# A change to a kernel

A Trainium2 kernel in raw Bass. Each change is traced through the code before it is run; then its result is given, and at the end why.

## The inputs

From the reference program:

~~~python
D_MODEL = 1024
BATCH = 1
SEQ = 256
DEPTH = 1
DEC_BATCH = 8
DEC_SEQ = 1
PAST_LEN = 1024
PAGE_SIZE = 128
N_HEADS = 16
N_KV_HEADS = 2
HEAD_DIM = 64
GROUP = N_HEADS // N_KV_HEADS
WINDOW = 128
ATTN_W = N_HEADS * HEAD_DIM
KV_W = N_KV_HEADS * HEAD_DIM
D_RNN = 1280
N_RNN_BLOCKS = 10
RNN_BLOCK = D_RNN // N_RNN_BLOCKS
CONV_W = 4
LRU_C = 8.0
N_EXPERTS = 32
TOP_K = 4
D_FF = 1024
SWIGLU_LIMIT = 7.0
SWIGLU_ALPHA = 1.702
MOE_BLOCK = 128
LN_EPS = 1e-5
DEEPNORM_ALPHA = (2 * DEPTH) ** 0.25
DEEPNORM_BETA = (8 * DEPTH) ** -0.25
PROJ_SPLITS = [ATTN_W, KV_W, KV_W, D_RNN, D_RNN, D_MODEL, D_MODEL]
PROJ_W = sum(PROJ_SPLITS)
kernel_name = "hybrid_swa_rglru_moe_deepnorm_step"
~~~

The reference program's inputs, by name, type and shape:

~~~text
x_prompt: float32 [1, 256, 1024]
x_sample: float32 [8, 1, 1024]
cache_k: float32 [1, 8, 128, 2, 64]
cache_v: float32 [1, 8, 128, 2, 64]
state_conv: float32 [1, 8, 3, 1280]
state_h: float32 [1, 8, 1280]
w_in: float32 [1, 1024, 5888]
attn_sinks: float32 [1, 16]
conv_w: float32 [1, 4, 1280]
conv_b: float32 [1, 1280]
rg_wa: float32 [1, 10, 128, 128]
rg_ba: float32 [1, 1280]
rg_wx: float32 [1, 10, 128, 128]
rg_bx: float32 [1, 1280]
rg_lambda: float32 [1, 1280]
w_attn_out: float32 [1, 1024, 1024]
w_rnn_out: float32 [1, 1280, 1024]
w_out: float32 [1, 1024, 1024]
ln1_g: float32 [1, 1024]
ln1_b: float32 [1, 1024]
w_router: float32 [1, 1024, 32]
b_router: float32 [1, 32]
w_up: float32 [1, 32, 1024, 2048]
b_up: float32 [1, 32, 2048]
w_down: float32 [1, 32, 1024, 1024]
b_down: float32 [1, 32, 1024]
ln2_g: float32 [1, 1024]
ln2_b: float32 [1, 1024]
~~~

## The kernel

This version passes the check below. Parts that the changes do not touch are left out, as marked.

~~~python
from contextlib import ExitStack
import numpy as np
import concourse.bass as bass
from concourse import mybir
F32 = mybir.dt.float32
F32R = mybir.dt.float32r
I32 = mybir.dt.int32
ALU = mybir.AluOpType
ACT = mybir.ActivationFunctionType
AX = mybir.AxisListType
P = 128
D = 1024
SEQ, DECB = 256, 8
T = SEQ + DECB
KD = D // P
TILES = [(0, 128), (128, 128), (256, 8)]
NH, NKV, HD = 16, 2, 64
# ... lines 18 to 20 left out
DR = 1280
RT = DR // P
CONV = 4
NE, TOPK, DFF = 32, 4, 1024
FT = 2 * DFF // P
LIMIT, SALPHA = 7.0, 1.702
ALPHA = 2.0 ** 0.25
EPS = 1e-5
PROJ = D + 2 * KVW + 2 * DR + 2 * D
CAP = 64
# ... lines 31 to 37 left out
RING = 6
SLOT = 2048
# ... lines 40 to 44 left out
C_ID, C_STACK, C_TRI, C_IOTA, C_DIST = 0, 128, 192, 320, 448
# ... lines 46 to 49 left out
C_W = C_EIDX + 1
# ... lines 51 to 58 left out
    for blk in range(2):
# ... lines 60 to 70 left out
def plan():
# ... lines 72 to 75 left out
    chunks, tiles = [], []
# ... lines 77 to 85 left out
    for name, what in (("r", "wa"), ("i", "wx")):
        chunks.append((what, 0))
# ... lines 88 to 104 stand in the diff
    chunks += [("wout", 2 * i) for i in range(4)] + [("ln1", 0), ("bup", 0)]
    return chunks, tiles, order, n_tiles_chunks
def build(nc, a):
    chunks, tiles, order, NPC = plan()
# ... lines 109 to 114 stand in the diff
    with ExitStack() as whole:
        def sb(name, shape, dt=F32, scope=whole):
            return scope.enter_context(nc.sbuf_tensor(name, shape, dt))
        def sem(name):
            return whole.enter_context(nc.semaphore(name))
        bank = [whole.enter_context(nc.psum_tensor(f"bank{i}", [P, 512], F32)) for i in range(8)]
        const = sb("const", [P, C_W])
        ident = const[:, C_ID:C_ID + P]
        stack = const[:, C_STACK:C_STACK + CAP]
        iota = const[:, C_IOTA:C_IOTA + P]
        raw = sb("raw", [P, RING, SLOT])
        xtok = sb("xtok", [P, 3, D])
# ... lines 127 to 133 left out
        stats = sb("stats", [P, 3, 12])
        mv = sb("mv", [P, 3, 2])
        sd = sb("sd", [P, 3])
        rstd = sb("rstd", [P, 3])
        warm = sb("warm", [P, 1])
        epsc = sb("epsc", [P, 1])
        early = ExitStack()
        xT = sb("xT", [P, KD, T], scope=early)
        first = ExitStack()
        parr = sb("parr", [80, P], scope=first)
        statr = sb("statr", [32, DR], scope=first)
# ... lines 145 to 149 left out
        stat = sb("stat", [P, RT, 32], scope=early)
        sink = sb("sink", [P, NH], scope=early)
        sinkc = sb("sinkc", [NH, 1], scope=early)
        wr = sb("wr", [P, KD, NE], scope=early)
        brb = sb("brb", [P, NE], scope=early)
# ... lines 155 to 165 left out
        otok = sb("otok", [P, 2, D], scope=early)
        oT = qT
        kc = sb("kc", [P, DECB, KVW], scope=early)
        vc = sb("vc", [P, DECB, KVW], scope=early)
        xrp = sb("xrp", [P, RT, T], scope=early)
        xrs = sb("xrs", [P, RT, DECB], scope=early)
        xc = sb("xc", [P, RT, T], scope=early)
        yr = sb("yr", [P, RT, T], scope=early)
        rg = sb("rg", [P, RT, T], scope=early)
        ig = sb("ig", [P, RT, T], scope=early)
        ga = sb("ga", [P, KD, T], scope=early)
        gb = sb("gb", [P, KD, T], scope=early)
        sg = sb("sg", [P, RT, T], scope=early)
        den = xrp
        hrec = xc
        sgf = sg[:, :, :].rearrange("p a b -> p (a b)")
        kcT = sgf[:, 0:1024].rearrange("p (b k) -> p b k", b=DECB)
        slog = sgf[0:NH, 1024:2048].rearrange("p (b k) -> p b k", b=DECB)
        qz = sgf[:, 2048:2176].rearrange("p (b h) -> p b h", b=DECB)
        pTs = sgf[:, 2176:2304].rearrange("p (b h) -> p b h", b=DECB)
# ... lines 186 to 192 stand in the diff
        rsm = rgf[:, 888:900].rearrange("p (i t) -> p i t", i=4)
        posmT = rgf[0:NE, 900:900 + T]
# ... lines 195 to 206 left out
        xh = sb("xh", [P, 3, D], F32R, scope=late)
        xl = sb("xl", [P, 3, D], F32R, scope=late)
        ysb = sb("ysb", [P, D], scope=late)
        gt = sb("gt", [P, T], scope=late)
        onehot = sb("onehot", [P, 3, 3 * CAP], F32R, scope=late)
# ... lines 212 to 216 left out
        yT = sb("yT", [P, KD, T], scope=late)
        late.close()
        s_const = sem("s_const")
        s_x = sem("s_x")
        s_par = sem("s_par")
# ... lines 222 to 224 left out
        s_bd = sem("s_bd")
# ... lines 226 to 229 left out
        x_turned = sem("x_turned")
        xT_ready = sem("xT_ready")
        par_turned = sem("par_turned")
        par_ready = sem("par_ready")
        tile_done = sem("tile_done")
        tile_evac = sem("tile_evac")
# ... lines 236 to 248 left out
        o_norm = sem("o_norm")
        o_turned = sem("o_turned")
        oT_ready = sem("oT_ready")
        conv_ready = sem("conv_ready")
        lam_in = sem("lam_in")
        lam_exp = sem("lam_exp")
        lam_ready = sem("lam_ready")
        gates_done = sem("gates_done")
        tanh_done = sem("tanh_done")
        ratio_ready = sem("ratio_ready")
        root_done = sem("root_done")
        decay_done = sem("decay_done")
        gelu_done = sem("gelu_done")
        y_rnn_ready = sem("y_rnn_ready")
        s_kt = sem("s_kt")
        s_kte = sem("s_kte")
        s_qz = sem("s_qz")
# ... lines 266 to 272 left out
        s_os = sem("s_os")
# ... lines 274 to 276 left out
        mix_done = sem("mix_done")
        pack_ready = sem("pack_ready")
        pack_turned = sem("pack_turned")
        rows_ready = sem("rows_ready")
        var_ready = sem("var_ready")
        sd_ready = sem("sd_ready")
        x1_ready = sem("x1_ready")
        x1_turned = sem("x1_turned")
        x1T_ready = sem("x1T_ready")
        logits_done = sem("logits_done")
# ... lines 287 to 306 left out
        xh_ready = sem("xh_ready")
        xl_ready = sem("xl_ready")
# ... lines 309 to 323 left out
        y_cleared = sem("y_cleared")
        final_done = sem("final_done")
        var2_ready = sem("var2_ready")
        sd2_ready = sem("sd2_ready")
        ln2_loaded = sem("ln2_loaded")
        fin_ready = sem("fin_ready")
        def slot(c):
            return raw[:, c % RING, :]
# ... lines 332 to 334 left out
        def chunk_ready(e, c):
            e.wait_ge(loaded[c % RING], 16 * loads(c))
        def low_ready(e, i, b):
            if i in ON_POOL:
# ... lines 339 to 344 stand in the diff
        block = whole.enter_context(nc.Block())
        @block.sync
        def _(sp):
# ... lines 348 to 353 left out
            def used(c):
                if c < NPC:
                    sp.wait_ge(tile_done, max(n for n in range(NT1) if tiles[n][2] == c) + 1)
                elif c < CH_RO:
                    sp.wait_ge(out_done, 2 * (c - CH_AO) + 2)
# ... lines 359 to 369 stand in the diff
                if kind == "win":
                    pieces = [(slot(c).rearrange("p (k n) -> p k n", k=KD), win[:, :, at0:at0 + 256])]
# ... lines 372 to 427 left out
        def _(pool):
# ... lines 429 to 448 left out
            with pool.Fori(0, blocks) as b:
                for i in ON_POOL:
                    pool.wait_ge(hi_ready, b * 12 + (i + 1))
                    pool.tensor_tensor(lo[:, i % SPLITS, :], slot(NCH + i), hi[:, i % SPLITS, :].bitcast(F32),
# ... lines 453 to 462 stand in the diff
                    else a[name][0].rearrange("(t p) -> t p", p=P)
                n = 40 if name == "conv_w" else RT
                act.dma_start(parr[r0:r0 + n, :], src).then_inc(s_par, 16)
                r0 += n
            act.dma_start(statr[0:24, :], a["state_conv"][0].rearrange("b j c -> (b j) c")).then_inc(s_par, 16)
            act.dma_start(statr[24:32, :], a["state_h"][0]).then_inc(s_par, 16)
# ... lines 469 to 472 left out
            act.dma_start(vc[0:P - 1, :, :], a["cache_v"][0, :, 1:WIN].rearrange("b w g d -> w b (g d)"))\
# ... lines 474 to 492 stand in the diff
                    last = act.activation(lg[:, h % 2, blk, :], lg[:, h % 2, blk, :], ACT.Exp,
                                          bias=negm[:, blk, h:h + 1], accum_out=rsum[:, blk, h:h + 1])
                last.then_inc(probs_ready, 1)
            for what, n in order:
                if what == "tile":
                    name, idx, _, _ = tiles[n]
# ... lines 499 to 507 left out
                    elif name in ("r", "i"):
# ... lines 509 to 511 left out
                        ins = act.activation((rg if name == "r" else ig)[:, idx, :], ps, ACT.Identity,
                                             bias=par[:, col:col + 1])
                    else:
# ... lines 515 to 520 stand in the diff
                    act.activation(ktok[:, :], bank[6][:, 256:384], ACT.Copy).then_inc(kv_ready, 1)
                    act.activation(kv8[:, :, :], bank[7][0:DECB, 0:256].rearrange("p (b n) -> p b n", b=2), ACT.Copy)\
                        .then_inc(kv_ready, 1)
                elif what == "step":
                    h = n - 1
                    if 0 <= h < NH:
# ... lines 527 to 529 left out
                        act.activation(pT[:, h % 2, :], bank[6][:, 0:384], ACT.Copy).then_inc(pT_ready, 1)
                    h = n - 2
                    if 0 <= h < NH:
                        act.wait_ge(pv_done, h + 1)
                        act.activation(otok[:, :, h * HD:(h + 1) * HD],
                                       bank[7][:, (h % 4) * P:(h % 4 + 1) * P].rearrange("p (b n) -> p b n", b=2),
                                       ACT.Copy).then_inc(o_ready, 1)
                    if n < NH:
                        exps(n)
# ... lines 539 to 544 stand in the diff
                            act.wait_ge(s_kt, j + 1)
# ... lines 546 to 548 left out
                    elif n == 1:
                        act.wait_ge(s_sm, 1)
                        act.activation(slog, slog, ACT.Exp).then_inc(s_ex, 1)
                        act.activation(srow[:, 1, :], srow[:, 1, :], ACT.Exp).then_inc(s_ex, 1)
                    elif n == 2:
# ... lines 554 to 599 stand in the diff
                    ins = act.activation(gx[:, h * 512:(h + 1) * 512], bank[6 + h][:, :], ACT.Copy)
# ... lines 601 to 616 left out
            with act.Fori(0, blocks) as b:
# ... lines 618 to 654 left out
                sigmoid(3)
# ... lines 656 to 683 stand in the diff
                if h == 0:
                    pe.wait_ge(kz_ready, 1)
                    pe.wait_ge(tile_evac, 10)
# ... lines 687 to 712 left out
            for what, n in order:
                if what == "tile":
# ... lines 715 to 718 left out
                    if n >= 4:
                        pe.wait_ge(tile_evac, n - 3)
                    if name in ("r", "i"):
                        pe.wait_ge(conv_ready, idx + 1 if name == "r" else RT)
                        last = pe.matmul(bank[n % 4][:, 0:T], slot(c)[:, idx * P:(idx + 1) * P], xc[:, idx, :],
                                         start=True, stop=True)
                    else:
                        w = slot(c).rearrange("p (k n) -> p k n", k=KD)
                        for k in range(KD):
# ... lines 728 to 733 stand in the diff
                    for blk in range(2):
                        pe.transpose(bank[6][:, blk * P:(blk + 1) * P], vT[:, blk * P:(blk + 1) * P], ident)
                    pe.transpose(bank[6][:, 256:384], kT[:, P:2 * P], ident)
                    pe.transpose(bank[7][0:DECB, 0:P], kT[:, SEQ:T], ident)
                    pe.transpose(bank[7][0:DECB, P:2 * P], vT[:, SEQ:T], ident).then_inc(kv_turned, 1)
                elif what == "step":
# ... lines 740 to 743 left out
                    if 0 <= n - 1 < NH:
# ... lines 745 to 750 stand in the diff
                        pe.wait_ge(scores_taken, NH)
# ... lines 752 to 755 left out
                    elif n == 1:
                        pe.wait_ge(s_kte, 2)
                        pe.wait_ge(s_qz, 1)
                        pe.wait_ge(o_ready, NH)
# ... lines 760 to 768 left out
                    else:
                        pe.wait_ge(s_pte, 1)
                        for b in range(DECB):
# ... lines 772 to 785 stand in the diff
                    pe.wait_ge(tile_evac, NT1)
                else:
                    pe.wait_ge(out_evac, m - 3)
                if m < 8:
                    c, half = CH_AO + m // 2, m % 2
                    w, src, kk = slot(c).rearrange("p (k n) -> p k n", k=KD), oT, KD
                else:
                    c, half = CH_RO + m - 8, 0
                    w, src, kk = slot(c)[:, 0:DR].rearrange("p (k n) -> p k n", k=RT), yr, RT
                    pe.wait_ge(y_rnn_ready, 1)
# ... lines 796 to 800 left out
            pe.wait_ge(pack_ready, 1)
            pe.wait_ge(oT_ready, 4)
            for g, (n0, n1) in enumerate(((0, 4), (4, 8), (8, 10))):
# ... lines 804 to 831 stand in the diff
                for u in range(t):
# ... lines 833 to 886 left out
            pe.wait_ge(xh_ready, 3)
            pe.wait_ge(xl_ready, 3)
            gather(0)
            gather(1)
# ... lines 891 to 897 stand in the diff
                    if j >= 2 and half == 0:
# ... lines 899 to 980 left out
        def _(dve):
            steps = [0]
            def link(ins):
                steps[0] += 1
                ins.then_inc(v, 1)
                dve.wait_ge(v, steps[0])
# ... lines 987 to 1033 left out
            def conv(n):
# ... lines 1035 to 1041 left out
                for j in range(1, CONV):
# ... lines 1043 to 1045 left out
                    ins = dve.scalar_tensor_tensor(out=os_, in0=src, scalar=w(j), in1=os_, op0=ALU.mult, op1=ALU.add)
                    if j < CONV - 1:
# ... lines 1048 to 1053 stand in the diff
                    if n < RT:
                        conv(n)
                elif what == "sample" and n == 0:
# ... lines 1057 to 1061 left out
                    last.then_inc(s_qz, 1)
# ... lines 1063 to 1082 left out
                elif what == "sample" and n == 3:
                    dve.wait_ge(s_pv, 1)
                    ps = bank[5][:, 0:P].rearrange("p (b h) -> p b h", b=DECB)
                    for g in range(2):
                        for q in range(2):
# ... lines 1088 to 1093 stand in the diff
                    dve.tensor_tensor(esk[:, :, :], negm[:, :, :],
                                      sink[:, :].unsqueeze(1).broadcast_to([P, 2, NH]), ALU.add).then_inc(den_in, 1)
# ... lines 1096 to 1098 left out
                    dve.wait_ge(o_ready, NH)
                    for blk in range(2):
# ... lines 1101 to 1125 stand in the diff
                ps = bank[m % 4][:, 0:T]
                if m < 8:
                    dve.tensor_tensor(ga[:, m, :], ga[:, m, :], ps, ALU.mult).then_inc(out_evac, 1)
                else:
                    f = m - 8
# ... lines 1131 to 1162 stand in the diff
                link(dve.tensor_scalar(R(0, t, n), l, v4, None, ALU.is_gt))
                link(dve.tensor_reduce(rsm[0:n, 1, t:t + 1], R(0, t, n), AX.X, ALU.add))
                link(dve.tensor_scalar(rsm[0:n, 1, t:t + 1], rsm[0:n, 1, t:t + 1], -1.0, float(TOPK),
                                       ALU.mult, ALU.add))
                link(dve.tensor_tensor_scan(R(2, t, n), ones[0:n, 0:NE], R(1, t, n), 0.0, ALU.mult, ALU.add))
# ... lines 1168 to 1173 stand in the diff
                link(dve.tensor_tensor(R(5, t, n), R(5, t, n), R(4, t, n), ALU.mult))
                link(dve.tensor_reduce(rsm[0:n, 2, t:t + 1], R(5, t, n), AX.X, ALU.add))
# ... lines 1176 to 1202 left out
            dve.memset(negj[:, 0:NE], 0.0)
# ... lines 1204 to 1209 stand in the diff
            dve.wait_ge(table_done, 1)
# ... lines 1211 to 1213 left out
            for half in range(2):
                dst = bup[:, :, :].rearrange("p (j h f) n -> p j h f n", j=NG, h=2)[:, :, half, :, :]
                dve.tensor_scalar(dst, bank[5 + half][:, 0:8 * NB].rearrange("p (j f n) -> p j f n", j=NG, f=2),
# ... lines 1217 to 1228 stand in the diff
                ins.then_inc(done, 1)
            def gates(col, done):
# ... lines 1231 to 1233 left out
                ins.then_inc(done, 1)
            def add(d, count):
# ... lines 1236 to 1238 left out
            one_hot(bass.ds(1, 1), onehot_ready)
# ... lines 1240 to 1249 stand in the diff
                    inner[0] += 1
                    ins.then_inc(vm, 1)
                    dve.wait_ge(vm, b * CHAIN + inner[0])
                def split(i):
                    dve.wait_ge(hi_ready, b * 12 + (i + 1))
                    dve.tensor_tensor(lo[:, i % SPLITS, :], slot(NCH + i), hi[:, i % SPLITS, :].bitcast(F32),
                                      ALU.subtract).then_inc(lo_ready, 1)
# ... lines 1257 to 1307 left out
            dve.wait_ge(gated_turned, blocks + 1)
# ... lines 1309 to 1318 stand in the diff
OUTS = [("o_yp", (1, SEQ, D)), ("o_ys", (DECB, 1, D)), ("o_kp", (1, 1, WIN, NKV, HD)), ("o_vp", (1, 1, WIN, NKV, HD)),
# ... lines 1320 to 1335 left out
~~~

## The check

Each version is built for the chip and then run in the instruction-level simulator with its race detector on. The run must end, and the outputs must be finite and agree with the reference within bounds. A version can fail by a data race, a semaphore race, a deadlock, NaN or inf, wrong values, a read of memory that it has not written, or a refusal by the build. The simulator fills memory that was never written with NaN and refuses most reads of bytes that still belong to an earlier tile.

## Change 1, to the kernel above

~~~diff
--- before.py
+++ after.py
@@ -88,17 +88,19 @@
         tiles.extend((name, n, len(chunks) - 1, 0) for n in range(RT))
     section("ga", off_ga, D)
     section("gb", off_gb, D)
+    placed = {("yr", 8): ("sample", 0), ("yr", 9): ("sample", 1), ("i", 9): ("sample", 2), ("ga", 0): ("sample", 3),
+              ("ga", 1): ("gate", 0), ("ga", 3): ("oturn", 0), ("ga", 5): ("gate", 1)}
     order = []
     step = 0
     for n, (name, idx, _, _) in enumerate(tiles):
         order.append(("tile", n))
-        if n == 3:
-            order.append(("kvturn", 0))
-        if name == "yr" or (name in ("ga", "gb") and step < NH + 2):
+        if n in (3, 5):
+            order.append(("parturn", 0) if n == 3 else ("kvturn", 0))
+        if name in ("xr", "yr") and step < NH + 2:
             order.append(("step", step))
             step += 1
-        if name == "gb" and idx in (2, 3, 5, 7):
-            order.append(("sample", (2, 3, 5, 7).index(idx)))
+        if (name, idx) in placed:
+            order.append(placed[name, idx])
     assert step == NH + 2
     n_tiles_chunks = len(chunks)
     chunks += [("wao", 256 * i) for i in range(4)] + [("wro", P * i) for i in range(8)]
@@ -109,6 +111,7 @@
     NCH = len(chunks)
     CH_AO, CH_RO, CH_OUT, CH_LN, CH_BUP = NPC, NPC + 4, NPC + 12, NPC + 16, NPC + 17
     NT1 = len(tiles)
+    N_GATES = max(n for n in range(NT1) if tiles[n][0] == "i") + 1
     def flat(name):
         ap = a[name]
         return ap[0]
@@ -186,7 +189,7 @@
         srow = sb("srow", [NH, 4, DECB], scope=early)
         pack = sb("pack", [P, RT, 20], scope=early)
         lamt = sb("lamt", [P, 8, RT], scope=early)
-        rgf = rg[:, :, :].rearrange("p a b -> p (a b)")
+        rgf = sgf[:, 1024:RT * T]
         rt = rgf[:, 0:768].rearrange("p (i t e) -> p i t e", i=8, t=3)
         lgt = rgf[:, 768:864].rearrange("p (t e) -> p t e", t=3)
         m8 = rgf[:, 864:888].rearrange("p (t e) -> p t e", t=3)
@@ -339,6 +342,8 @@
                 e.wait_ge(lo_pool_ready, b * len(ON_POOL) + (ON_POOL.index(i) + 1))
             else:
                 e.wait_ge(lo_ready, b * len(ON_DVE) + (ON_DVE.index(i) + 1))
+        TURN_TO = (0, 1, 6, 7, 0)
+        LOGITS = (5, 4, 1)
         CBANK = (6, 7)
         LOADED0 = [16 * loads(NCH + i) for i in range(12)]
         PER_BLOCK = [16 * (loads(NCH + i + 12) - loads(NCH + i)) for i in range(12)]
@@ -359,11 +364,15 @@
                 elif c < CH_OUT:
                     sp.wait_ge(out_done, 8 + c - CH_RO + 1)
                 elif c < CH_LN:
-                    sp.wait_ge(mix_done, c - CH_OUT + 1)
+                    sp.wait_ge(mix_done, 3)
                 elif c == CH_LN:
                     sp.wait_ge(x1_ready, 3)
                 else:
                     sp.wait_ge(table_done, 1)
+            sp.dma_start(const[:, :], a["consts"]).then_inc(s_const, 16)
+            for t in range(2):
+                sp.dma_start(xtok[:, t, :], a["x_prompt"][0, t * P:(t + 1) * P, :]).then_inc(s_x, 16)
+            sp.dma_start(xtok[0:DECB, 2, :], a["x_sample"][:, 0, :]).then_inc(s_x, 16)
             for c, (kind, at0) in enumerate(chunks):
                 if c >= RING:
                     used(c - RING)
@@ -453,10 +462,6 @@
                                        ALU.subtract).then_inc(lo_pool_ready, 1)
         @block.scalar
         def _(act):
-            act.dma_start(const[:, :], a["consts"]).then_inc(s_const, 16)
-            for t in range(2):
-                act.dma_start(xtok[:, t, :], a["x_prompt"][0, t * P:(t + 1) * P, :]).then_inc(s_x, 16)
-            act.dma_start(xtok[0:DECB, 2, :], a["x_sample"][:, 0, :]).then_inc(s_x, 16)
             r0 = 0
             for name in ("conv_w", "conv_b", "rg_ba", "rg_bx", "rg_lambda"):
                 src = a[name][0].rearrange("j (t p) -> (j t) p", p=P) if name == "conv_w" \
@@ -474,19 +479,17 @@
                 .then_inc(s_cache, 16)
             act.dma_start(wr[:, :, :], flat("w_router").rearrange("(k p) e -> p k e", p=P)).then_inc(s_bd, 16)
             act.dma_start(brb[:, :], a["b_router"].partition_broadcast(P)).then_inc(s_bd, 16)
-            def turned_x(ready, done):
-                for g in range(5):
-                    act.wait_ge(ready, g + 1)
-                    if g < 4:
-                        t, d0 = g // 2, 4 * (g % 2)
-                        act.activation(xT[:, d0:d0 + 4, t * P:(t + 1) * P],
-                                       bank[g][:, :].rearrange("p (d n) -> p d n", d=4), ACT.Copy).then_inc(done, 1)
-                    else:
-                        act.activation(xT[:, :, SEQ:T], bank[4][:, 0:64].rearrange("p (d n) -> p d n", d=KD),
-                                       ACT.Copy).then_inc(done, 1)
-            turned_x(x_turned, xT_ready)
-            act.wait_ge(lam_in, 1)
-            act.activation(lamt[:, 2, :], lamt[:, 1, :], ACT.Exp, scale=-1.0).then_inc(lam_exp, 1)
+            def turned_x(g, frm, ready, done):
+                act.wait_ge(ready, g + 1)
+                if g < 4:
+                    t, d0 = g // 2, 4 * (g % 2)
+                    act.activation(xT[:, d0:d0 + 4, t * P:(t + 1) * P],
+                                   bank[frm][:, :].rearrange("p (d n) -> p d n", d=4), ACT.Copy).then_inc(done, 1)
+                else:
+                    act.activation(xT[:, :, SEQ:T], bank[frm][:, 0:64].rearrange("p (d n) -> p d n", d=KD),
+                                   ACT.Copy).then_inc(done, 1)
+            for g in range(5):
+                turned_x(g, g, x_turned, xT_ready)
             def exps(h):
                 act.wait_ge(max_ready, h + 1)
                 for blk in range(2):
@@ -515,6 +518,8 @@
                         ins = act.activation({"yr": yr, "ga": ga, "gb": gb}[name][:, idx, :], ps, ACT.Copy)
                     ins.then_inc(tile_evac, 1)
                 elif what == "kvturn":
+                    act.wait_ge(lam_in, 1)
+                    act.activation(lamt[:, 2, :], lamt[:, 1, :], ACT.Exp, scale=-1.0).then_inc(lam_exp, 1)
                     act.wait_ge(kv_turned, 1)
                     act.activation(vtok[:, :, :], bank[6][:, 0:256].rearrange("p (b n) -> p b n", b=2), ACT.Copy)\
                         .then_inc(kv_ready, 1)
@@ -539,6 +544,35 @@
                     if n == NH + 1:
                         act.wait_ge(den_in, 1)
                         act.activation(esk[:, :, :], esk[:, :, :], ACT.Exp).then_inc(sinkexp, 1)
+                elif what == "parturn":
+                    pass
+                elif what == "gate" and n == 0:
+                    act.wait_ge(tile_evac, N_GATES)
+                    act.activation(rg[:, :, :], rg[:, :, :], ACT.Sigmoid).then_inc(gates_done, 1)
+                    act.wait_ge(gates_done, 1)
+                    act.wait_ge(lam_ready, 1)
+                    act.wait_ge(s_os, 1)
+                    for n_ in range(RT):
+                        act.activation(sg[:, n_, :], rg[:, n_, :], ACT.Tanh, scale=lamt[:, 7, n_:n_ + 1])\
+                            .then_inc(tanh_done, 1)
+                    act.activation(ig[:, :, :], ig[:, :, :], ACT.Sigmoid).then_inc(gates_done, 1)
+                elif what == "gate":
+                    act.wait_ge(tanh_done, RT)
+                    for n_ in range(RT):
+                        act.activation(rg[:, n_, :], rg[:, n_, :], ACT.Exp, scale=lamt[:, 6, n_:n_ + 1])\
+                            .then_inc(decay_done, 1)
+                    act.activation(yr[:, :, :], yr[:, :, :], ACT.Gelu_apprx_tanh).then_inc(gelu_done, 1)
+                    act.wait_ge(ratio_ready, 1)
+                    act.activation(sg[:, :, :], sg[:, :, :], ACT.Sqrt, scale=2.0).then_inc(root_done, 1)
+                elif what == "oturn":
+                    for g in range(4):
+                        act.wait_ge(o_turned, g + 1)
+                        if g == 0:
+                            act.wait_ge(s_qz, 1)
+                        blk, d0 = g // 2, 4 * (g % 2)
+                        act.activation(oT[:, d0:d0 + 4, blk * P:(blk + 1) * P],
+                                       bank[4 + g][:, :].rearrange("p (d n) -> p d n", d=4), ACT.Copy)\
+                            .then_inc(oT_ready, 1)
                 else:
                     if n == 0:
                         for j in range(2):
@@ -554,46 +588,27 @@
                         act.wait_ge(s_ptt, 1)
                         act.activation(pTs, bank[4][:, 0:P].rearrange("p (b h) -> p b h", b=DECB), ACT.Copy)\
                             .then_inc(s_pte, 1)
-            for g in range(4):
-                act.wait_ge(o_turned, g + 1)
-                if g == 0:
-                    act.wait_ge(s_qz, 1)
-                blk, d0 = g // 2, 4 * (g % 2)
-                act.activation(oT[:, d0:d0 + 4, blk * P:(blk + 1) * P],
-                               bank[4 + g][:, :].rearrange("p (d n) -> p d n", d=4), ACT.Copy).then_inc(oT_ready, 1)
             act.wait_ge(tile_evac, NT1)
-            act.activation(rg[:, :, :], rg[:, :, :], ACT.Sigmoid).then_inc(gates_done, 1)
-            act.wait_ge(gates_done, 1)
-            act.wait_ge(lam_ready, 1)
-            act.wait_ge(s_os, 1)
-            for n in range(RT):
-                act.activation(sg[:, n, :], rg[:, n, :], ACT.Tanh, scale=lamt[:, 7, n:n + 1]).then_inc(tanh_done, 1)
-            act.activation(ig[:, :, :], ig[:, :, :], ACT.Sigmoid).then_inc(gates_done, 1)
             act.activation(ga[:, :, :], ga[:, :, :], ACT.Sigmoid).then_inc(gates_done, 1)
             act.activation(gb[:, :, :], gb[:, :, :], ACT.Sigmoid).then_inc(gates_done, 1)
-            act.wait_ge(tanh_done, RT)
-            for n in range(RT):
-                act.activation(rg[:, n, :], rg[:, n, :], ACT.Exp, scale=lamt[:, 6, n:n + 1]).then_inc(decay_done, 1)
-            act.activation(yr[:, :, :], yr[:, :, :], ACT.Gelu_apprx_tanh).then_inc(gelu_done, 1)
-            act.wait_ge(ratio_ready, 1)
-            act.activation(sg[:, :, :], sg[:, :, :], ACT.Sqrt, scale=2.0).then_inc(root_done, 1)
             for g, (c0, w) in enumerate(((0, 512), (512, 512), (1024, 256))):
                 act.wait_ge(pack_turned, g + 1)
                 act.activation(rows[:, c0:c0 + w], bank[5 + g][0:20, 0:w], ACT.Copy).then_inc(rows_ready, 1)
-            def roots(ready, done):
-                for t, (_, n) in enumerate(TILES):
-                    act.wait_ge(ready, t + 1)
-                    act.activation(sd[0:n, t:t + 1], mv[0:n, t, 1:2], ACT.Sqrt, bias=epsc[0:n, :]).then_inc(done, 1)
-            roots(var_ready, sd_ready)
-            turned_x(x1_turned, x1T_ready)
+            def root(t, ready, done):
+                n = TILES[t][1]
+                act.wait_ge(ready, t + 1)
+                act.activation(sd[0:n, t:t + 1], mv[0:n, t, 1:2], ACT.Sqrt, bias=epsc[0:n, :]).then_inc(done, 1)
+            for t, (_, n) in enumerate(TILES):
+                root(t, var_ready, sd_ready)
+                for g in ((0, 1), (2, 3), (4,))[t]:
+                    turned_x(g, TURN_TO[g], x1_turned, x1T_ready)
+                act.activation(xh[0:n, t, :], xtok[0:n, t, :], ACT.Copy).then_inc(xh_ready, 1)
             for t, (_, n) in enumerate(TILES):
                 act.wait_ge(top_ready, t + 1)
                 act.activation(rt[0:n, 5, t, :], lgt[0:n, t, :], ACT.Exp, bias=rsm[0:n, 0, t:t + 1])\
                     .then_inc(exp_ready, 1)
             act.wait_ge(table_ready, 1)
             blocks = act.value_load(tablei[0:1, NB:NB + 1], min_val=NE, max_val=NB)
-            for t, (_, n) in enumerate(TILES):
-                act.activation(xh[0:n, t, :], xtok[0:n, t, :], ACT.Copy).then_inc(xh_ready, 1)
             def take_gather(count):
                 act.wait_ge(gathered, count)
                 for h in range(2):
@@ -656,28 +671,25 @@
                 take_turned(b + 2)
             take_y(blocks)
             take_gt(blocks + 2)
-            roots(var2_ready, sd2_ready)
+            for t in range(3):
+                root(t, var2_ready, sd2_ready)
         @block.tensor
         def _(pe):
             pe.wait_ge(s_const, 16)
             pe.wait_ge(s_x, 48)
-            def turn_x(done, first_wait=None):
-                for g in range(4):
+            def turn_x(g, to, done):
+                if g < 4:
                     t, d0 = g // 2, 4 * (g % 2)
                     for j in range(4):
-                        last = pe.transpose(bank[g][:, j * P:(j + 1) * P], xtok[:, t, (d0 + j) * P:(d0 + j + 1) * P],
+                        last = pe.transpose(bank[to][:, j * P:(j + 1) * P], xtok[:, t, (d0 + j) * P:(d0 + j + 1) * P],
                                             ident)
-                    last.then_inc(done, 1)
-                for d in range(KD):
-                    last = pe.transpose(bank[4][:, d * 8:d * 8 + 8], xtok[0:DECB, 2, d * P:(d + 1) * P],
-                                        ident[0:DECB, 0:DECB])
+                else:
+                    for d in range(KD):
+                        last = pe.transpose(bank[to][:, d * 8:d * 8 + 8], xtok[0:DECB, 2, d * P:(d + 1) * P],
+                                            ident[0:DECB, 0:DECB])
                 last.then_inc(done, 1)
-            turn_x(x_turned)
-            pe.wait_ge(s_par, 16 * 7)
-            pe.transpose(bank[5][:, 0:80], parr[:, :], ident[0:80, 0:80]).then_inc(par_turned, 1)
-            for n in range(RT):
-                last = pe.transpose(bank[6][:, n * 32:(n + 1) * 32], statr[:, n * P:(n + 1) * P], ident[0:32, 0:32])
-            last.then_inc(par_turned, 1)
+            for g in range(5):
+                turn_x(g, g, x_turned)
             pe.wait_ge(xT_ready, 5)
             def scores(h):
                 g, par_ = h // GROUP, h % 2
@@ -728,6 +740,13 @@
                             last = pe.matmul(bank[n % 4][:, 0:T], w[:, k, half * P:(half + 1) * P], xT[:, k, :],
                                              start=k == 0, stop=k == KD - 1)
                     last.then_inc(tile_done, 1)
+                elif what == "parturn":
+                    pe.wait_ge(s_par, 16 * 7)
+                    pe.transpose(bank[5][:, 0:80], parr[:, :], ident[0:80, 0:80]).then_inc(par_turned, 1)
+                    for k in range(RT):
+                        last = pe.transpose(bank[6][:, k * 32:(k + 1) * 32], statr[:, k * P:(k + 1) * P],
+                                            ident[0:32, 0:32])
+                    last.then_inc(par_turned, 1)
                 elif what == "kvturn":
                     pe.wait_ge(tile_evac, 2)
                     pe.wait_ge(par_ready, 2)
@@ -745,6 +764,17 @@
                         turn_probs(n - 1)
                     if 0 <= n - 2 < NH:
                         weigh(n - 2)
+                elif what == "gate":
+                    pass
+                elif what == "oturn":
+                    pe.wait_ge(o_norm, 2)
+                    pe.wait_ge(s_os, 1)
+                    for g in range(4):
+                        blk, d0 = g // 2, 4 * (g % 2)
+                        for j in range(4):
+                            last = pe.transpose(bank[4 + g][:, j * P:(j + 1) * P], otok[:, blk, (d0 + j) * P:(d0 + j + 1) * P],
+                                                ident)
+                        last.then_inc(o_turned, 1)
                 else:
                     if n == 0:
                         pe.wait_ge(s_new, 32)
@@ -772,14 +802,6 @@
                             last = pe.matmul(bank[5][:, b * NH:(b + 1) * NH], vc[:, b, :], pTs[:, b, :],
                                              start=True, stop=True)
                         last.then_inc(s_pv, 1)
-            pe.wait_ge(o_norm, 2)
-            pe.wait_ge(s_os, 1)
-            for g in range(4):
-                blk, d0 = g // 2, 4 * (g % 2)
-                for j in range(4):
-                    last = pe.transpose(bank[4 + g][:, j * P:(j + 1) * P], otok[:, blk, (d0 + j) * P:(d0 + j + 1) * P],
-                                        ident)
-                last.then_inc(o_turned, 1)
             pe.wait_ge(oT_ready, 4)
             for m in range(16):
                 if m < 4:
@@ -804,28 +826,42 @@
                 for n in range(n0, n1):
                     last = pe.transpose(bank[5 + g][0:20, (n - n0) * P:(n - n0 + 1) * P], pack[:, n, :], ident)
                 last.then_inc(pack_turned, 1)
-            mix = [(bank[4], bank[5]), (bank[6], bank[7]), (bank[0], bank[1])]
+            mix = [(bank[4], bank[5]), (bank[6], bank[7]), (bank[2], bank[3])]
             pe.wait_ge(merged_ready, 8)
             pe.wait_ge(rows_ready, 3)
-            for cc in range(4):
-                chunk_ready(pe, CH_OUT + cc)
-                w = slot(CH_OUT + cc).rearrange("p (k n) -> p k n", k=2)
-                for kk in range(2):
-                    k = 2 * cc + kk
-                    for t, (t0, n) in enumerate(TILES):
-                        for h in range(2):
-                            last = pe.matmul(mix[t][h][0:n, :], ga[:, k, t0:t0 + n], w[:, kk, h * 512:(h + 1) * 512],
-                                             start=k == 0, stop=k == KD - 1)
-                last.then_inc(mix_done, 1)
+            def mix_tile(t, k0, k1):
+                t0, n = TILES[t]
+                for k in range(k0, k1):
+                    chunk_ready(pe, CH_OUT + k // 2)
+                    w = slot(CH_OUT + k // 2).rearrange("p (k n) -> p k n", k=2)
+                    for h in range(2):
+                        last = pe.matmul(mix[t][h][0:n, :], ga[:, k, t0:t0 + n],
+                                         w[:, k % 2, h * 512:(h + 1) * 512], start=k == 0, stop=k == KD - 1)
+                if k1 == KD:
+                    last.then_inc(mix_done, 1)
+            def logits(t):
+                t0, n = TILES[t]
+                pe.wait_ge(x1T_ready, (2, 4, 5)[t])
+                for k in range(KD):
+                    last = pe.matmul(bank[LOGITS[t]][0:n, 0:NE], xT[:, k, t0:t0 + n], wr[:, k, :],
+                                     start=k == 0, stop=k == KD - 1)
+                last.then_inc(logits_done, 1)
+            mix_tile(0, 0, KD)
+            mix_tile(1, 0, KD)
+            pe.wait_ge(x1_ready, 1)
+            turn_x(0, TURN_TO[0], x1_turned)
+            turn_x(1, TURN_TO[1], x1_turned)
+            mix_tile(2, 0, KD // 2)
+            pe.wait_ge(s_bd, 32)
+            logits(0)
+            pe.wait_ge(x1_ready, 2)
+            turn_x(2, TURN_TO[2], x1_turned)
+            turn_x(3, TURN_TO[3], x1_turned)
+            mix_tile(2, KD // 2, KD)
+            logits(1)
             pe.wait_ge(x1_ready, 3)
-            turn_x(x1_turned)
-            pe.wait_ge(x1T_ready, 5)
-            pe.wait_ge(s_bd, 32)
-            for t, (t0, n) in enumerate(TILES):
-                for k in range(KD):
-                    last = pe.matmul(bank[5][0:n, t * NE:(t + 1) * NE], xT[:, k, t0:t0 + n], wr[:, k, :],
-                                     start=k == 0, stop=k == KD - 1)
-            last.then_inc(logits_done, 1)
+            turn_x(4, TURN_TO[4], x1_turned)
+            logits(2)
             pe.wait_ge(mask_ready, 3)
             mask = lambda t, n: rt[0:n, 4, t, :]
             for t, (t0, n) in enumerate(TILES):
@@ -891,7 +927,7 @@
             turn_gathered(1)
             pe.sem_inc(split_free, SPLITS)
             pe.sem_inc(gated_turned, 1)
-            pe.wait_ge(y_cleared, 1)
+            pe.wait_ge(y_cleared, 2)
             with pe.Fori(0, blocks) as b:
                 def up(i):
                     j, half = i // 2, i % 2
@@ -1048,6 +1084,26 @@
                         link(ins)
                     else:
                         ins.then_inc(conv_ready, 1)
+            def recurrence():
+                dve.wait_ge(tanh_done, RT)
+                link(dve.tensor_copy(pack[:, :, 0:3], xrp[:, :, SEQ:SEQ + 3]))
+                link(dve.tensor_scalar(den[:, :, :], sg[:, :, :], 1.0, None, ALU.add))
+                link(dve.reciprocal(den[:, :, :], den[:, :, :]))
+                dve.tensor_tensor(sg[:, :, :], sg[:, :, :], den[:, :, :], ALU.mult).then_inc(ratio_ready, 1)
+                dve.wait_ge(gates_done, 2)
+                link(dve.tensor_tensor(ig[:, :, :], ig[:, :, :], xc[:, :, :], ALU.mult))
+                dve.wait_ge(root_done, 1)
+                link(dve.tensor_tensor(ig[:, :, :], ig[:, :, :], sg[:, :, :], ALU.mult))
+                dve.wait_ge(decay_done, RT)
+                for n in range(RT):
+                    dve.tensor_tensor_scan(hrec[:, n, 0:SEQ], rg[:, n, 0:SEQ], ig[:, n, 0:SEQ], 0.0, ALU.mult, ALU.add)
+                link(dve.tensor_tensor(hrec[:, :, SEQ:T], rg[:, :, SEQ:T], stat[:, :, 24:32], ALU.mult))
+                link(dve.tensor_tensor(hrec[:, :, SEQ:T], hrec[:, :, SEQ:T], ig[:, :, SEQ:T], ALU.add))
+                dve.wait_ge(gelu_done, 1)
+                dve.tensor_tensor(yr[:, :, :], yr[:, :, :], hrec[:, :, :], ALU.mult).then_inc(y_rnn_ready, 1)
+                dve.tensor_copy(pack[:, :, 3:4], hrec[:, :, SEQ - 1:SEQ])
+                dve.tensor_copy(pack[:, :, 4:12], xrs[:, :, :])
+                dve.tensor_copy(pack[:, :, 12:20], hrec[:, :, SEQ:T]).then_inc(pack_ready, 1)
             for what, n in order:
                 if what == "step" and n < NH:
                     softmax_head(n)
@@ -1088,6 +1144,8 @@
                             dst = oT[q * 64:q * 64 + 64, 4 * g:4 * g + 4, SEQ:T].rearrange("p f b -> p b f")
                             last = dve.tensor_copy(dst, ps[g * 64:g * 64 + 64, :, 8 * g + q:8 * g + 8:2])
                     last.then_inc(s_os, 1)
+                elif what == "gate" and n == 1:
+                    recurrence()
                 if what == "step" and n == NH + 1:
                     dve.wait_ge(probs_ready, NH)
                     dve.wait_ge(max_ready, NH)
@@ -1101,25 +1159,6 @@
                         o = otok[:, blk, :].rearrange("p (h d) -> p h d", h=NH)
                         dve.tensor_tensor(o, o, esk[:, blk, :].unsqueeze(2).broadcast_to([P, NH, HD]), ALU.mult)\
                             .then_inc(o_norm, 1)
-            dve.wait_ge(tanh_done, RT)
-            link(dve.tensor_copy(pack[:, :, 0:3], xrp[:, :, SEQ:SEQ + 3]))
-            link(dve.tensor_scalar(den[:, :, :], sg[:, :, :], 1.0, None, ALU.add))
-            link(dve.reciprocal(den[:, :, :], den[:, :, :]))
-            dve.tensor_tensor(sg[:, :, :], sg[:, :, :], den[:, :, :], ALU.mult).then_inc(ratio_ready, 1)
-            dve.wait_ge(gates_done, 2)
-            link(dve.tensor_tensor(ig[:, :, :], ig[:, :, :], xc[:, :, :], ALU.mult))
-            dve.wait_ge(root_done, 1)
-            link(dve.tensor_tensor(ig[:, :, :], ig[:, :, :], sg[:, :, :], ALU.mult))
-            dve.wait_ge(decay_done, RT)
-            for n in range(RT):
-                dve.tensor_tensor_scan(hrec[:, n, 0:SEQ], rg[:, n, 0:SEQ], ig[:, n, 0:SEQ], 0.0, ALU.mult, ALU.add)
-            link(dve.tensor_tensor(hrec[:, :, SEQ:T], rg[:, :, SEQ:T], stat[:, :, 24:32], ALU.mult))
-            link(dve.tensor_tensor(hrec[:, :, SEQ:T], hrec[:, :, SEQ:T], ig[:, :, SEQ:T], ALU.add))
-            dve.wait_ge(gelu_done, 1)
-            dve.tensor_tensor(yr[:, :, :], yr[:, :, :], hrec[:, :, :], ALU.mult).then_inc(y_rnn_ready, 1)
-            dve.tensor_copy(pack[:, :, 3:4], hrec[:, :, SEQ - 1:SEQ])
-            dve.tensor_copy(pack[:, :, 4:12], xrs[:, :, :])
-            dve.tensor_copy(pack[:, :, 12:20], hrec[:, :, SEQ:T]).then_inc(pack_ready, 1)
             dve.wait_ge(gates_done, 4)
             for m in range(16):
                 dve.wait_ge(out_done, m + 1)
@@ -1131,32 +1170,29 @@
                     dve.tensor_tensor(gb[:, f, :], gb[:, f, :], ps, ALU.mult).then_inc(out_evac, 1)
                     dve.wait_ge(out_evac, m + 1)
                     dve.tensor_tensor(ga[:, f, :], ga[:, f, :], gb[:, f, :], ALU.add).then_inc(merged_ready, 1)
-            def norm(psums, var_sem, sd_sem, g_row, b_row, done):
-                for t, (_, n) in enumerate(TILES):
-                    for h in range(2):
-                        x = xtok[0:n, t, h * 512:(h + 1) * 512]
-                        link(dve.scalar_tensor_tensor(out=x, in0=x, scalar=ALPHA, in1=psums[t][h][0:n, :],
-                                                      op0=ALU.mult, op1=ALU.add))
-                        link(dve.bn_stats(stats[0:n, t, h * 6:h * 6 + 6], x))
-                    dve.bn_aggr(mv[0:n, t, :], stats[0:n, t, :]).then_inc(var_sem, 1)
-                for t, (_, n) in enumerate(TILES):
-                    x = xtok[0:n, t, :]
-                    dve.wait_ge(sd_sem, t + 1)
-                    link(dve.reciprocal(rstd[0:n, t:t + 1], sd[0:n, t:t + 1]))
-                    link(dve.tensor_scalar(x, x, mv[0:n, t, 0:1], rstd[0:n, t:t + 1], ALU.subtract, ALU.mult))
-                    link(dve.tensor_tensor(x, x, g_row[0:n, :], ALU.mult))
-                    dve.tensor_tensor(x, x, b_row[0:n, :], ALU.add).then_inc(done, 1)
-            dve.wait_ge(mix_done, 4)
-            chunk_ready(dve, CH_LN)
-            norm([(bank[4], bank[5]), (bank[6], bank[7]), (bank[0], bank[1])], var_ready, sd_ready,
-                 slot(CH_LN)[:, 0:D], slot(CH_LN)[:, D:2 * D], x1_ready)
-            dve.wait_ge(logits_done, 1)
-            dve.wait_ge(s_bd, 32)
+            def moments(t, psums, var_sem):
+                n = TILES[t][1]
+                for h in range(2):
+                    x = xtok[0:n, t, h * 512:(h + 1) * 512]
+                    link(dve.scalar_tensor_tensor(out=x, in0=x, scalar=ALPHA, in1=psums[h][0:n, :],
+                                                  op0=ALU.mult, op1=ALU.add))
+                    link(dve.bn_stats(stats[0:n, t, h * 6:h * 6 + 6], x))
+                dve.bn_aggr(mv[0:n, t, :], stats[0:n, t, :]).then_inc(var_sem, 1)
+            def normalise(t, sd_sem, g_row, b_row, done):
+                n = TILES[t][1]
+                x = xtok[0:n, t, :]
+                dve.wait_ge(sd_sem, t + 1)
+                link(dve.reciprocal(rstd[0:n, t:t + 1], sd[0:n, t:t + 1]))
+                link(dve.tensor_scalar(x, x, mv[0:n, t, 0:1], rstd[0:n, t:t + 1], ALU.subtract, ALU.mult))
+                link(dve.tensor_tensor(x, x, g_row[0:n, :], ALU.mult))
+                dve.tensor_tensor(x, x, b_row[0:n, :], ALU.add).then_inc(done, 1)
             R = lambda i, t, n: rt[0:n, i, t, :]
-            for t, (_, n) in enumerate(TILES):
+            def select(t):
+                n = TILES[t][1]
+                dve.wait_ge(logits_done, t + 1)
                 l = lgt[0:n, t, :]
                 v4 = m8[0:n, t, TOPK - 1:TOPK]
-                link(dve.tensor_tensor(l, bank[5][0:n, t * NE:(t + 1) * NE], brb[0:n, :], ALU.add))
+                link(dve.tensor_tensor(l, bank[LOGITS[t]][0:n, 0:NE], brb[0:n, :], ALU.add))
                 link(dve.max(m8[0:n, t, :], l))
                 dve.tensor_scalar(rsm[0:n, 0, t:t + 1], m8[0:n, t, 0:1], -1.0, None, ALU.mult).then_inc(top_ready, 1)
                 dve.tensor_scalar(R(1, t, n), l, v4, None, ALU.is_equal)
@@ -1168,6 +1204,19 @@
                 link(dve.scalar_tensor_tensor(out=R(3, t, n), in0=R(2, t, n), scalar=rsm[0:n, 1, t:t + 1],
                                               in1=R(1, t, n), op0=ALU.is_le, op1=ALU.mult))
                 dve.tensor_tensor(R(4, t, n), R(0, t, n), R(3, t, n), ALU.add).then_inc(mask_ready, 1)
+            chunk_ready(dve, CH_LN)
+            dve.wait_ge(s_bd, 32)
+            mixed = [(bank[4], bank[5]), (bank[6], bank[7]), (bank[2], bank[3])]
+            for t in range(3):
+                dve.wait_ge(mix_done, t + 1)
+                moments(t, mixed[t], var_ready)
+                normalise(t, sd_ready, slot(CH_LN)[:, 0:D], slot(CH_LN)[:, D:2 * D], x1_ready)
+                if t == 1:
+                    select(0)
+                    dve.memset(onehot[:, :, :].bitcast(F32), 0.0)
+            select(1)
+            select(2)
+            dve.memset(yT[:, :, :], 0.0)
             dve.wait_ge(mask_ready, 3)
             for t, (_, n) in enumerate(TILES):
                 dve.wait_ge(exp_ready, t + 1)
@@ -1204,6 +1253,11 @@
             dve.tensor_tensor(negj[:, NE:NB], ohw[:, 2, :], ohw[:, 1, :], ALU.mult)
             dve.tensor_copy(selm[:, 0:NE], ident[0:NE, 0:NE])
             dve.tensor_copy(selm[:, NE:NB], ohw[:, 1, :])
+            dve.wait_ge(xh_ready, 3)
+            for t, (_, n) in enumerate(TILES):
+                dve.tensor_tensor(xl[0:n, t, :], xtok[0:n, t, :], xh[0:n, t, :].bitcast(F32), ALU.subtract)\
+                    .then_inc(xl_ready, 1)
+            dve.memset(bank[4][:, :], 0.0).then_inc(y_cleared, 1)
             dve.wait_ge(route_turned, 1)
             dve.tensor_copy(posmT[:, :], bank[0][0:NE, 0:T])
             dve.tensor_copy(gateT[:, :], bank[1][0:NE, 0:T]).then_inc(routeT_ready, 1)
@@ -1217,12 +1271,9 @@
                                   float(half), None, ALU.add)
             dve.tensor_copy(tablei[0:1, 0:NB], bank[7][0:1, 32:32 + NB])
             link(dve.tensor_scalar(tablei[0:1, NB:NB + 1], bank[7][0:1, 16:17], float(NE), None, ALU.add))
+            dve.memset(bank[5][:, :], 0.0).then_inc(y_cleared, 1)
+            dve.wait_ge(y_cleared, 2)
             dve.wait_ge(s_out, 16 * N_OUT)
-            link(dve.memset(yT[:, :, :], 0.0))
-            link(dve.memset(onehot[:, :, :].bitcast(F32), 0.0))
-            link(dve.memset(bank[4][:, :], 0.0))
-            dve.memset(bank[5][:, :], 0.0).then_inc(y_cleared, 1)
-            dve.wait_ge(y_cleared, 1)
             def one_hot(col, done):
                 for t, (_, n) in enumerate(TILES):
                     ins = dve.tensor_scalar(onehot[0:n, t, CAP:2 * CAP], iota[0:n, 0:CAP], posb[0:n, col, t], None, ALU.is_equal)
@@ -1240,10 +1291,6 @@
             dve.sem_inc(hT_taken, 2)
             dve.sem_inc(table_ready, 1)
             blocks = dve.value_load(tablei[0:1, NB:NB + 1], min_val=NE, max_val=NB)
-            dve.wait_ge(xh_ready, 3)
-            for t, (_, n) in enumerate(TILES):
-                dve.tensor_tensor(xl[0:n, t, :], xtok[0:n, t, :], xh[0:n, t, :].bitcast(F32), ALU.subtract)\
-                    .then_inc(xl_ready, 1)
             with dve.Fori(0, blocks) as b:
                 inner = [0]
                 def chain(ins):
@@ -1309,10 +1356,11 @@
             gates(bass.ds(blocks, 1), gated_ready)
             for d in range(KD):
                 add(d, blocks * 8 + (d + 1))
-            dve.wait_ge(final_done, 3)
             dve.wait_ge(ln2_loaded, 48)
-            norm([(bank[0], bank[1]), (bank[2], bank[3]), (bank[4], bank[5])], var2_ready, sd2_ready,
-                 raw[:, 0, 0:D], raw[:, 0, D:2 * D], fin_ready)
+            for t in range(3):
+                dve.wait_ge(final_done, t + 1)
+                moments(t, (bank[2 * t], bank[2 * t + 1]), var2_ready)
+                normalise(t, sd2_ready, raw[:, 0, 0:D], raw[:, 0, D:2 * D], fin_ready)
 INS = ["x_prompt", "x_sample", "cache_k", "cache_v", "state_conv", "state_h", "w_in", "attn_sinks", "conv_w", "conv_b",
        "rg_wa", "rg_ba", "rg_wx", "rg_bx", "rg_lambda", "w_attn_out", "w_rnn_out", "w_out", "ln1_g", "ln1_b",
        "w_router", "b_router", "w_up", "b_up", "w_down", "b_down", "ln2_g", "ln2_b"]
~~~

### Trace

1. Hunks in order.
- `plan`: new `placed`; `parturn` after tile 3, `kvturn` after tile 5, steps on xr/yr, samples at yr8, yr9, i9, ga0, gates at ga1/ga5, `oturn` at ga3.
- `N_GATES` added. `rgf` moves from `rg` to `sgf[:,1024:2640]`. `TURN_TO`, `LOGITS` added.
- SP: mix chunks are freed at `mix_done` 3; const/x loads move here from ACT.
- ACT: `turned_x` per group; lambda Exp into `kvturn`; gate blocks, `oturn`; per-tile root, turn and `xh`.
- PE: `turn_x` per group, `parturn`, `oturn`, per-tile mix (tile 2 in banks 2, 3), per-tile logits; `y_cleared` 2.
- DVE: `recurrence` at gate 1, `moments`, `normalise`, `select`, earlier memsets and `xl`; final norm per tile.

2. Steps: is the count right? 10 xr and 10 yr tiles give 20 slots, capped at NH+2 = 18. Steps 0..9 go on xr, 10..17 on yr0..yr7. The assert holds. Sample 0 at yr8 follows step 17, and sample 1 needs `o_ready` NH, which ACT issues by step 17.

3. Start of PE. Tiles 0..3 fill banks 0..3 with no DVE dependence, then `parturn` writes banks 5 and 6. `s_par` 112 is five parameter and two state loads on ACT, issued before any ACT wait. `tile_evac` n-3 first matters at tile 4. `kvturn` waits `par_ready` 2 before reusing bank 6. The ACT part of `kvturn` waits `lam_in`, then performs Exp before `kv_turned`; even a DVE prologue holding `par_ready` until `lam_exp` would be released. No cycle appears.

4. `parr` and `statr` sit in scope `first`, and are now read after tiles 0..3 rather than before. Could an early evacuation overwrite them? The names placed at lines 145 to 149 and 155 to 165 are left out, so the overlay cannot be established. Step writes (`lg`, `pT`) come after `kvturn` and thus after `par_ready` 2.

5. conv: `conv(n)` is called at step n, now on tile xr n instead of yr n. ACT evacuates that tile before its own step n. The wait within conv is left out; a wait for its own tile is satisfied. r tiles wait `conv_ready` idx+1; conv 0..9 are in steps 0..9, earlier in DVE order.

6. Gate 0. ACT waits `tile_evac` N_GATES, the last i tile, which covers rg, ig, yr and the r/i matmuls reading xc. It waits `s_os` 1 before writing sg. The kcT, slog, qz and pTs views of sg have finished by `s_pv`, hence by `s_os`. `lam_ready` is retained. Tanh reads rg after `gates_done` 1; gate 1 waits `tanh_done` RT before Exp overwrites rg.

7. Recurrence: `den` is xrp. All conv reads are earlier on DVE and the pack copy of xrp is linked first. It waits `gates_done` 2: the rg and ig increments, both in gate 0. The ga/gb sigmoids come later, so only those two can meet it. Later `gates_done` 4 is reached after `tile_evac` NT1. ACT Sqrt waits `ratio_ready`, which DVE issues without needing gate 1 results; `decay_done` and `gelu_done` precede that wait on ACT. This closes without a cycle.

8. `oturn` on PE writes banks 4..7 after `o_norm` 2 and `s_os` 1. `o_norm` is issued at step 17, before sample 0. Bank 5 was read for `s_os`. ACT writes oT columns 0..255 after the last score; DVE wrote 256..263. Disjoint.

9. Ring: four out chunks, LN and bup make exactly 6 slots. Chunk NCH replaces CH_OUT and waits `mix_done` 3, raised after tile 2's last k. All four chunks are resident together, their predecessors being freed by `out_done`; no load needs a later mix.

10. Mix and x1 banks. Mix 0 uses 4,5: `oT_ready` 4 and `rows_ready` 3 free them. Mix 2 uses 2,3: m=14,15 were evacuated before `merged_ready` 8. Turns 0,1 go to banks 0,1, also free. Logits 0 use bank 5, read by `moments(0)` before `x1_ready` 1. Turns 2,3 use 6,7 after `x1_ready` 2. Logits 1 use bank 4. Turn 4 uses bank 0 and logits 2 bank 1, both taken by ACT at `x1T_ready` 2. Bank × quadrant clearing of the `has_written` bits by `first_mm`, in the Trainium skill's PSUM page, cannot disturb tile 2's open group, as nothing else touches banks 2,3.

11. Cycle in the interleave? DVE t=0 needs `mix_done` 1 and `sd_ready` 1. At t=1 it needs `mix_done` 2, already issued; `select(0)` needs `logits_done` 1, for which PE needs `x1_ready` 1 and `x1T_ready` 2. ACT supplies these before root(1). For t=2 PE needs `x1_ready` 2, issued before `select(0)`. Last trip: `x1_ready` 3, turn 4, `x1T_ready` 5, logits 2, select 2. It runs through.

12. xT halves: ACT writes columns 128..255, logits 0 reads 0..127. Disjoint. ACT reads xtok for `xh` after `x1_turned`, itself after `x1_ready`.

13. Late overlay. Previously ACT wrote `xh` after `table_ready`, itself after DVE's `s_out` wait. Now `xh`, `xl`, onehot and yT are written before `s_out`. Do they cover an output DMA source, ga during mix 2, or wr/xT during logits? The start of late and its tensors before `xh` (lines 195 to 206) are left out. Moving `rgf` to sg is consistent with keeping router data off those bytes, but proves nothing about the others. This remains the chief open risk.

14. `rgf` size: 1616 elements; `posmT` ends at 1164, a following 264 would end at 1428. It fits in what is printed. sg's last DVE read is linked well before `lgt` is written.

15. `y_cleared`: bank 4 memset comes after `select(1)` read it, bank 5 after bup was read; two increments, PE and DVE both wait 2. Whether route matmuls use bank 4 is left out.

16. `xl` waits `xh_ready` 3, which ACT issues before the exp loop. No block. Final norm: `final_done` t+1 with disjoint bank pairs; root(t) follows each `var2_ready`. `ln2_loaded` retained.

17. No printed line gives a cycle, wrong count or bank conflict. The riskiest new access is the early `xh`/onehot/yT write without `s_out`; its closure depends on unseen placement, so a data race is the alternative. The forecast is a pass with moderate confidence.

Verdict before the run: it passes the check (chance of passing: 62 in 100).

### Result

The version passed the check.

## Why change 1 passed

A near version failed with a data race:

~~~text
PsumBankConflict: PSUM bank conflict (core 0): PE WRITE(bank5) and the earlier DVE READ(bank5) both use PSUM bank 5, partitions 0-31, and nothing orders them: the earlier instruction is DVE instruction #260 and engine PE is only synchronized with DVE instructions through #259.
Prior Instruction I-3021 : DVE TensorTensor wait:S[logits_done]>=1 out=[dt.float32@sg_set+1792:[[2640, 128], [1, 32]]] in=[dt.float32@bank5_set:[[512, 128], [1, 32]], dt.float32@brb_set:[[32, 128], [1, 32]]] op=AluOpType.add  update:S[v]++1
[cut]
~~~

From that version to this one:

~~~diff
--- before.py
+++ after.py
@@ -344,4 +344,5 @@
                 e.wait_ge(lo_ready, b * len(ON_DVE) + (ON_DVE.index(i) + 1))
         TURN_TO = (0, 1, 6, 7, 0)
+        LOGITS = (5, 4, 1)
         CBANK = (6, 7)
         LOADED0 = [16 * loads(NCH + i) for i in range(12)]
@@ -843,5 +844,5 @@
                 pe.wait_ge(x1T_ready, (2, 4, 5)[t])
                 for k in range(KD):
-                    last = pe.matmul(bank[5][0:n, t * NE:(t + 1) * NE], xT[:, k, t0:t0 + n], wr[:, k, :],
+                    last = pe.matmul(bank[LOGITS[t]][0:n, 0:NE], xT[:, k, t0:t0 + n], wr[:, k, :],
                                      start=k == 0, stop=k == KD - 1)
                 last.then_inc(logits_done, 1)
@@ -1192,5 +1193,5 @@
                 l = lgt[0:n, t, :]
                 v4 = m8[0:n, t, TOPK - 1:TOPK]
-                link(dve.tensor_tensor(l, bank[5][0:n, t * NE:(t + 1) * NE], brb[0:n, :], ALU.add))
+                link(dve.tensor_tensor(l, bank[LOGITS[t]][0:n, 0:NE], brb[0:n, :], ALU.add))
                 link(dve.max(m8[0:n, t, :], l))
                 dve.tensor_scalar(rsm[0:n, 0, t:t + 1], m8[0:n, t, 0:1], -1.0, None, ALU.mult).then_inc(top_ready, 1)
~~~

The weakest place is the overlap of `select(t)` on DVE with the next `logits` on PE. PE enters `logits(1)` after `x1_ready` 2 and `x1T_ready` 4. The `x1_ready` 2 increment ends `normalise(1)`, just before `select(0)` reads the logits. No wait makes PE follow that read.

The line that keeps this right is `LOGITS = (5, 4, 1)`. `select(0)` reads bank 5 while `logits(1)` writes bank 4, whose reads in `moments(0)` precede `x1_ready` 1. `logits(2)` writes bank 1, which ACT emptied by `x1T_ready` 2, while `select(1)` reads bank 4.

The near version put all three tiles in `bank[5]`, apart only in columns `t * NE:(t + 1) * NE`. Its message names DVE #260, waiting `logits_done` 1 and writing `sg_set+1792`. That is `lgt` of tile 0 (1024 + 768), so `select(0)`. #259 is likely the `x1_ready` 2 increment, and the PE write likely `logits(1)`. The rule is in the message and in the Trainium skill's PSUM page: two engines on one bank and quadrant must be ordered, disjoint columns included. The old kernel also used bank 5, but raised `logits_done` once, after all three tiles, and DVE waited for it.

The trace in hindsight. The forecast was right. Step 10 decided it by walking the banks, but it only states "Logits 1 use bank 4". It never asks what `select(0)` is reading meanwhile, which is the risk that the near version's run exposes.

Step 11 is false in "ACT supplies these": of the two, ACT supplies only `x1T_ready` 2, while `x1_ready` 1 comes from DVE's `normalise(0)`. The no-cycle finding still stands.

Steps 4, 13 and 15 rested on left-out lines: the overlay of `parr` and `statr`, the placement of the late tensors, and the route matmuls' banks. Step 5 left part of the conv wait unseen. The pass settles these doubts for the simulator only. A chip was not run.

To carry over. When a stage over several tiles is split so that one engine reads tile t while PE writes tile t+1, check that the tiles use different PSUM banks or that PE waits for the read; separate columns of one bank are not enough.
